# A change to a kernel

A Trainium2 kernel in Tile for eight cores. Each change is traced through the code before it is run; then its result is given, and at the end why.

## The inputs

From the reference program:

~~~python
D_MODEL = 1024
BATCH = 1
SEQ = 256
DEPTH = 1
RG_WIDTH = D_MODEL
RG_BLOCKS = 8
RG_CONV = 4
RG_C = 8.0
SG_WIDTH = D_MODEL
SG_GROUPS = 8
SG_CHUNK = 128
ATT_HEADS = 8
HEAD_DIM = D_MODEL // ATT_HEADS
ATT_WIDTH = ATT_HEADS * HEAD_DIM
MOBA_BLOCK = 256
MOBA_TOPK = 3
Q_CHUNK = 16
D_FF = 3 * D_MODEL
FFN_CONV = 3
LN_EPS = 1e-5
DEEPNORM_ALPHA = (2 * DEPTH) ** 0.25
DEEPNORM_BETA = (8 * DEPTH) ** -0.25
NEG = -1e30
IN_WIDTHS = (RG_WIDTH, RG_WIDTH, SG_WIDTH, SG_WIDTH, ATT_WIDTH, ATT_WIDTH, ATT_WIDTH,
             D_MODEL, D_MODEL, D_MODEL)
D_IN = sum(IN_WIDTHS)
IN_SPLITS = tuple(sum(IN_WIDTHS[:i]) for i in range(1, len(IN_WIDTHS)))
kernel_name = "hybrid_rglru_gmlp_moba_deepnorm"
_first_inputs = setup_float32
_narrow_inputs = setup_float32
~~~

The reference program's inputs, by name, type and shape, before any split over the cores:

~~~text
x: bfloat16 [1, 256, 1024]
w_in: bfloat16 [1, 1024, 10240]
conv_rg_w: bfloat16 [1, 4, 1024]
conv_rg_b: bfloat16 [1, 1024]
w_rgate: bfloat16 [1, 8, 128, 128]
b_rgate: bfloat16 [1, 1024]
w_igate: bfloat16 [1, 8, 128, 128]
b_igate: bfloat16 [1, 1024]
lru_lambda: bfloat16 [1, 1024]
sgu_ln_g: bfloat16 [1, 1024]
sgu_ln_b: bfloat16 [1, 1024]
w_spatial: bfloat16 [1, 8, 128, 128]
b_spatial: bfloat16 [1, 8, 128]
w_out: bfloat16 [1, 1024, 1024]
ln_mix_g: bfloat16 [1, 1024]
ln_mix_b: bfloat16 [1, 1024]
w_ffn_up: bfloat16 [1, 1024, 6144]
conv_ffn_w: bfloat16 [1, 3, 3072]
conv_ffn_b: bfloat16 [1, 3072]
w_ffn_down: bfloat16 [1, 3072, 1024]
ln_ffn_g: bfloat16 [1, 1024]
ln_ffn_b: bfloat16 [1, 1024]
~~~

## The kernel

This version passes the check below.

~~~python
from concourse import bass, mybir
F32 = mybir.dt.float32
BF = mybir.dt.bfloat16
ACT = mybir.ActivationFunctionType
OP = mybir.AluOpType
GROUPS = [list(range(8))]
ALPHA = 2.0 ** 0.25
EPS = 1e-5
SCALE = 128.0 ** -0.5
NEG = -1e30
SV, Q, K, AX, V, SU, AG, GA, GS, GM = 3, 4, 5, 0, 6, 2, 1, 7, 8, 9
LOAD_ORDER = (SV, AX, Q, K, V, SU, AG, GA, GS, GM)
def input_shard_spec():
    ax = ("core_a", "core_b", "hbm")
    return {
        "w_rgate": (None, ax, None, None),
        "w_igate": (None, ax, None, None),
        "w_spatial": (None, ax, None, None),
        "b_spatial": (None, ax, None),
        "conv_rg_w": (None, None, ax),
        "conv_rg_b": (None, ax),
        "b_rgate": (None, ax),
        "b_igate": (None, ax),
        "lru_lambda": (None, ax),
        "sgu_ln_g": (None, ax),
        "sgu_ln_b": (None, ax),
        "w_out": (None, None, ax),
        "conv_ffn_w": (None, None, ax),
        "conv_ffn_b": (None, ax),
        "w_ffn_down": (None, ax, None),
    }
def kernel(tc, ins, outs):
    nc = tc.nc
    E = mybir.EngineType
    with (
        tc.sbuf_pool(name="sb", bufs=1) as sb,
        tc.psum_pool(name="pp", bufs=1) as pp,
    ):
        def P(n, shape=(128, 512), dt=F32):
            return pp.tile(list(shape), dt, name=f"P{n}", tag=f"P{n}")
        def S(name, shape, dt=BF):
            return sb.tile(list(shape), dt, name=name, tag=name)
        stat_all = S("stat_all", [128, 8, 12], F32)
        mer_all = [S(f"mer_all{i}", [128, 8, 128]) for i in range(2)]
        z_all = [S("z_all0", [128, 8, 130]), S("z_all1", [128, 8, 128])]
        zst_all = [S(f"zst_all{i}", [128, 8, 2], F32) for i in range(2)]
        rc = [S(f"rc{i}", [128, 1024]) for i in range(2)]
        fin_all = [S(f"fin_all{i}", [64, 8, 256]) for i in range(2)]
        with tc.collective(
            replica_groups=GROUPS,
            shared_outs=[t[:] for t in (stat_all, *mer_all, *zst_all, *rc, *fin_all)]
            + [t[:, :, 0:128] for t in z_all],
            sems=9,
        ) as cc:
            with tc.manual_schedule(engines={E.PE, E.Activation, E.DVE, E.Pool, E.SP}):
                body(tc, nc, ins, outs, cc, cc.sems, P, S, stat_all, mer_all, z_all, zst_all, rc, fin_all)
def body(tc, nc, ins, outs, cc, sem, P, S, stat_all, mer_all, z_all, zst_all, rc, fin_all):
    ins = {k: v[:] for k, v in ins.items()}
    ve, sc, gp, pe, sy = nc.vector, nc.scalar, nc.gpsimd, nc.tensor, nc.sync
    AXX = mybir.AxisListType.X
    def bcast(dst, src, s, pat, kind="repeat"):
        return cc.remote_dma_broadcast_einops(dst, src, remote_sem=s, **{kind: pat})
    x_sb = S("x_sb", [128, 2, 1024])
    xin = ins["x"][0].rearrange("(i p) c -> p i c", p=128)
    sy.dma_start(out=x_sb[:, 0], in_=xin[:, 0])
    sc.dma_start(out=x_sb[:, 1], in_=xin[:, 1])
    pid_s = sy.partition_id()
    win = ins["w_in"][0].rearrange("(k p) (g c) -> p k g c", p=128, g=10)
    w = {g: S(f"w{g}", [128, 8, 128]) for g in LOAD_ORDER}
    def after(inst, *earlier):
        for e in earlier:
            tc.add_manual_dep(inst.ins, e.ins.name, mybir.DependencyInfo(
                mybir.DependencyClass.Sync, mybir.DependencyReason.DATA), reason="load order")
    def load_w(g, *earlier):
        after(sy.dma_start(out=w[g][:], in_=win[:, :, g, bass.ds(pid_s * 128, 128)]), *earlier)
    vecA = S("vecA", [5, 128])
    vecB = S("vecB", [3, 128])
    vec2 = S("vec2", [30, 128])
    wri = S("wri", [128, 2, 128])
    sc.dma_start(out=vecA[4:5], in_=ins["lru_lambda"])
    sc.dma_start(out=vecA[0:4], in_=ins["conv_rg_w"][0])
    for g in LOAD_ORDER[:3]:
        load_w(g)
    wsrc = S("wsrc", [128, 512])
    ve.memset(wsrc[:], 0.0)
    ident = S("ident", [128, 128])
    ve.memset(ident[:], 1.0)
    gp.affine_select(out=ident[:], in_=ident[:], pattern=[[-1, 128]], compare_op=OP.is_equal,
                     fill=0.0, base=0, channel_multiplier=1)
    gp.dma_start(out=vecB[0:1, :], in_=ins["conv_rg_b"])
    gp.dma_start(out=vecB[1:2, :], in_=ins["b_rgate"])
    gp.dma_start(out=vecB[2:3, :], in_=ins["b_igate"])
    gp.dma_start(out=wri[:, 0], in_=ins["w_rgate"][0, 0])
    gp.dma_start(out=wri[:, 1], in_=ins["w_igate"][0, 0])
    cmask = S("cmask", [128, 128])
    ve.memset(cmask[:], 0.0)
    gp.affine_select(out=cmask[:], in_=cmask[:], pattern=[[-1, 128]], compare_op=OP.is_ge,
                     fill=NEG, base=0, channel_multiplier=1)
    triu = S("triu", [128, 128])
    ve.memset(triu[:], 1.0)
    gp.affine_select(out=triu[:], in_=triu[:], pattern=[[1, 128]], compare_op=OP.is_ge,
                     fill=0.0, base=0, channel_multiplier=-1)
    wsp = S("wsp", [128, 128])
    gp.dma_start(out=wsp[:], in_=ins["w_spatial"][0, 0])
    bs_row = S("bs_row", [1, 128])
    gp.dma_start(out=bs_row[:], in_=ins["b_spatial"][0])
    gp.dma_start(out=vec2[28:29, :], in_=ins["sgu_ln_g"])
    gp.dma_start(out=vec2[29:30, :], in_=ins["sgu_ln_b"])
    gp.dma_start(out=vec2[0:9, :], in_=ins["conv_ffn_w"][0].rearrange("t (m c) -> (t m) c", c=128))
    gp.dma_start(out=vec2[9:12, :], in_=ins["conv_ffn_b"].rearrange("o (m c) -> (o m) c", c=128))
    gp.dma_start(out=vec2[12:20, :], in_=ins["ln_mix_g"].rearrange("o (m c) -> (o m) c", c=128))
    gp.dma_start(out=vec2[20:28, :], in_=ins["ln_mix_b"].rearrange("o (m c) -> (o m) c", c=128))
    scr = S("scr", [128, 1], F32)
    one = S("one", [128, 1], F32)
    ve.memset(one[:], 0.5)
    def table(f):
        sc.activation(scr[:], one[:], f)
    table(ACT.Softplus)
    warm_ps = P(7)
    def warm(n):
        for _ in range(n):
            pe.matmul(warm_ps[:], wsrc[:, 0:128], wsrc[:], start=True, stop=True)
    warm(6)
    ones_r = S("ones_r", [1, 128])
    ve.memset(ones_r[:], 1.0)
    ones_m = S("ones_m", [128, 128])
    ve.memset(ones_m[:], 1.0)
    mhalf = S("mhalf", [128, 1], F32)
    ve.memset(mhalf[:], -0.5)
    xpad = S("xpad", [128, 259])
    ve.memset(xpad[:, 0:3], 0.0)
    hpad = S("hpad", [128, 3, 258])
    ve.memset(hpad[:, :, 0:2], 0.0)
    sel = S("sel", [128, 4, 16, 4])
    ve.memset(sel[:], 0.0)
    zop = [S(f"zop{i}", [128, 8, 16, 4]) for i in range(2)]
    for i in range(2):
        ve.memset(zop[i][:], 0.0)
    inv = S("inv", [128, 1])
    ve.memset(inv[:], 1.0 / 1024)
    epsc = S("epsc", [128, 1], F32)
    ve.memset(epsc[:], EPS)
    pid_v = ve.partition_id()
    identf = S("identf", [128, 128], F32)
    ve.tensor_copy(identf[:], ident[:])
    s16 = S("s16", [128, 16])
    with nc.allow_low_precision("exact 0/1 sums"):
        ve.tensor_reduce(s16[:], ident[:].rearrange("p (r t) -> p t r", t=16), AXX, OP.add)
    for q in range(4):
        ve.tensor_copy(sel[:, q, :, q], s16[:])
    b16 = S("b16", [64, 16], F32)
    ve.tensor_reduce(b16[:], ident[0:64, 0:64].rearrange("p (t q) -> p t q", q=4), AXX, OP.add)
    blk = S("blk", [64, 16, 4], F32)
    ve.tensor_scalar(blk[:], b16[:].unsqueeze(2).broadcast_to([64, 16, 4]), 1.0 / 1024, None, OP.mult)
    selo = S("selo", [128, 16, 4], F32)
    ve.tensor_copy(selo[:], identf[:, bass.ds(pid_v * 16, 16)].unsqueeze(2).broadcast_to([128, 16, 4]))
    xT = S("xT", [128, 8, 256])
    for i in range(2):
        tp = P(i, [128, 8, 128], BF)
        for k in range(8):
            pe.transpose(tp[:, k], x_sb[:, i, k * 128:(k + 1) * 128], ident[:])
        xt_done = ve.tensor_copy(xT[:, 0:4, i * 128:(i + 1) * 128], tp[:, 0:4])
        sc.copy(xT[:, 4:8, i * 128:(i + 1) * 128], tp[:, 4:8])
    load_w(LOAD_ORDER[3], xt_done)
    load_w(LOAD_ORDER[4])
    row4 = S("row4", [4, 4, 256])
    for n, nm in enumerate(("ln_mix_g", "ln_mix_b", "ln_ffn_g", "ln_ffn_b")):
        sy.dma_start(out=row4[:, n], in_=ins[nm].rearrange("o (q c) -> (o q) c", q=4))
    vA = P(2, [128, 6], BF)
    pe.transpose(vA[:, 0:5], vecA[:], ident[0:5, 0:5])
    vca = S("vca", [128, 5], F32)
    ve.tensor_copy(vca[:], vA[:, 0:5])
    sp = S("sp", [128, 1], F32)
    sc.activation(sp[:], vca[:, 4:5], ACT.Softplus, scale=-1.0)
    table(ACT.Gelu_apprx_tanh)
    sp4 = S("sp4", [128, 2], F32)
    ve.tensor_scalar(sp4[:, 0:1], sp[:], 4.0, None, OP.mult)
    ve.tensor_scalar(sp4[:, 1:2], sp[:], -4.0, None, OP.mult)
    dg = S("dg", [128, 4, 128])
    for k in range(4):
        ve.tensor_scalar(dg[:, k], ident[:], vca[:, k:k + 1], None, OP.mult)
    def proj(g, bank):
        ps = P(bank, [128, 256])
        for k in range(8):
            pe.matmul(ps[:], w[g][:, k], xT[:, k], start=(k == 0), stop=(k == 7))
        return ps
    def proj_tok(g, bank):
        ps = P(bank, [128, 2, 128])
        for i in range(2):
            for k in range(8):
                pe.matmul(ps[:, i], xT[:, k, i * 128:(i + 1) * 128], w[g][:, k], start=(k == 0), stop=(k == 7))
        return ps
    svps = proj_tok(SV, 6)
    sv = S("sv", [128, 2, 128], F32)
    sc.activation(sv[:], svps[:], ACT.Gelu_apprx_tanh)
    table(ACT.Exp)
    stat = S("stat", [128, 12], F32)
    for i in range(2):
        st_done = ve.bn_stats(stat[:, i * 6:(i + 1) * 6], sv[:, i])
    for g in LOAD_ORDER[5:]:
        load_w(g, *((st_done,) if g == LOAD_ORDER[5] else ()))
    inc = bcast(stat_all[:], stat[:], sem[0], "R p f -> S p R f")
    cc.wait_inc(sem[0], inc, acquire=[stat_all[:]])
    warm(2)
    ps = proj(AX, 4)
    ve.tensor_copy(xpad[:, 3:259], ps[:])
    vB = P(2, [128, 4], BF)
    pe.transpose(vB[:, 0:3], vecB[:], ident[0:3, 0:3])
    warm(1)
    cps = P(5, [128, 256])
    for k in range(4):
        pe.matmul(cps[:], dg[:, k], xpad[:, k:k + 256], start=(k == 0), stop=(k == 3))
    vcb = S("vcb", [128, 3], F32)
    ve.tensor_copy(vcb[:], vB[:, 0:3])
    xc = S("xc", [128, 256])
    ve.tensor_scalar(xc[:], cps[:], vcb[:, 0:1], None, OP.add)
    hb = S("hb", [128, 2], F32)
    ve.tensor_scalar(hb[:], vcb[:, 1:3], 0.5, None, OP.mult)
    ps = proj(Q, 0)
    qT = S("qT", [128, 256])
    sc.mul(qT[:], ps[:], SCALE)
    rg = P(6, [128, 2, 256])
    for j in range(2):
        pe.matmul(rg[:, j], wri[:, j], xc[:], start=True, stop=True)
    th = S("th", [128, 2, 256], F32)
    for j in range(2):
        sc.activation(th[:, j], rg[:, j], ACT.Tanh, bias=hb[:, j:j + 1], scale=0.5)
    a_t = S("a_t", [128, 256], F32)
    sc.activation(a_t[:], th[:, 0], ACT.Exp, bias=sp4[:, 1:2], scale=sp4[:, 1:2])
    tz = S("tz", [128, 256], F32)
    sc.activation(tz[:], th[:, 0], ACT.Tanh, bias=sp4[:, 0:1], scale=sp4[:, 0:1])
    wps = P(2, [128, 128], BF)
    pe.transpose(wps[:], wsp[:], ident[:])
    wT = S("wT", [128, 128])
    ve.tensor_mul(wT[:], wps[:], triu[:])
    ax_own = S("ax_own", [128, 256], F32)
    ve.tensor_scalar(ax_own[:].unsqueeze(1), xT[:, bass.ds(pid_v, 1), :], ALPHA, None, OP.mult)
    ps = proj(K, 1)
    kT = S("kT", [128, 256])
    ve.tensor_copy(kT[:], ps[:])
    ix = S("ix", [128, 256], F32)
    ve.scalar_tensor_tensor(ix[:], th[:, 1], 1.0, xc[:], OP.add, OP.mult)
    rps = P(3, [128, 2, 128])
    pe.matmul(rps[:, 0], ones_m[:], wT[:], start=True, stop=True)
    pe.matmul(rps[:, 1], ones_r[:], bs_row[:], start=True, stop=True)
    lgs = []
    for i in range(2):
        n = 128 * (i + 1)
        lg = P((2, 4)[i], [128, 256])
        pe.matmul(lg[:, n - 128:n], ident[:], cmask[:], start=True, stop=False, skip_group_check=True)
        lgs.append(lg)
    for i in range(2):
        n = 128 * (i + 1)
        if i:
            pe.matmul(lgs[i][:, 0:128], qT[:, 128:256], kT[:, 0:128], start=False, stop=False, skip_group_check=True)
        pe.matmul(lgs[i][:, n - 128:n], qT[:, i * 128:(i + 1) * 128], kT[:, n - 128:n], start=False, stop=True,
                  skip_group_check=True)
    nmax = S("nmax", [128, 2], F32)
    rsum = S("rsum", [128, 2], F32)
    rinv = S("rinv", [128, 2], F32)
    p = [S(f"p{i}", [128, 128 * (i + 1)]) for i in range(2)]
    pn = [S(f"pn{i}", [128, 128 * (i + 1)]) for i in range(2)]
    asq = S("asq", [128, 256], F32)
    om = S("om", [128, 256], F32)
    for i in range(2):
        n = 128 * (i + 1)
        ve.tensor_reduce(nmax[:, i:i + 1], lgs[i][:, 0:n], AXX, OP.max, negate=True)
        if i == 0:
            ve.tensor_mul(asq[:], a_t[:], a_t[:])
        else:
            ve.scalar_tensor_tensor(om[:], asq[:], 1.0, tz[:], OP.add, OP.mult)
        sc.activation(p[i][:], lgs[i][:, 0:n], ACT.Exp, bias=nmax[:, i:i + 1], accum_out=rsum[:, i:i + 1])
    sq = S("sq", [128, 256], F32)
    table(ACT.Sqrt)
    sc.activation(sq[:], om[:], ACT.Sqrt)
    table(ACT.Gelu_apprx_tanh)
    mv = S("mv", [128, 2, 2], F32)
    sview = stat_all[:].rearrange("p r (i s) -> p i r s", i=2)
    for i in range(2):
        ve.bn_aggr(mv[:, i], sview[:, i])
    ve.tensor_scalar(mv[:, :, 1], mv[:, :, 1], EPS, None, OP.add)
    rs = S("rs", [128, 2], F32)
    gp.tensor_tensor(rs[:], mv[:, :, 1], mhalf[:].broadcast_to([128, 2]), OP.pow)
    for i in range(2):
        ve.reciprocal(rinv[:, i:i + 1], rsum[:, i:i + 1])
        ve.tensor_scalar(pn[i][:], p[i][:], rinv[:, i:i + 1], None, OP.mult)
    ps = proj_tok(V, 5)
    v_sb = S("v_sb", [128, 2, 128])
    ve.tensor_copy(v_sb[:], ps[:])
    supS = proj(SU, 0)
    su = S("su", [128, 256])
    sc.activation(su[:], supS[:], ACT.Gelu_apprx_tanh)
    tps = P(1, [128, 3, 128], BF)
    pT = S("pT", [128, 3, 128])
    for blkno, (i, j) in enumerate(((0, 0), (1, 0), (1, 1))):
        pe.transpose(tps[:, blkno], pn[i][:, j * 128:(j + 1) * 128], ident[:])
    ve.tensor_copy(pT[:], tps[:])
    vn = S("vn", [128, 2, 128])
    for i in range(2):
        ve.tensor_scalar(vn[:, i], sv[:, i], mv[:, i, 0:1], rs[:, i:i + 1], OP.subtract, OP.mult)
    u_t = S("u_t", [128, 256], F32)
    ve.tensor_mul(u_t[:], sq[:], ix[:])
    h_t = S("h_t", [128, 256], F32)
    ve.tensor_tensor_scan(h_t[:], a_t[:], u_t[:], 0.0, OP.mult, OP.add)
    vps2 = P(4, [128, 30], BF)
    pe.transpose(vps2[:], vec2[:], ident[0:30, 0:30])
    vc2 = S("vc2", [128, 30], F32)
    ve.tensor_copy(vc2[:], vps2[:])
    agps = proj(AG, 5)
    ga = S("ga", [128, 256])
    sc.activation(ga[:], agps[:], ACT.Gelu_apprx_tanh)
    rsb = S("rsb", [128, 128], F32)
    bsb = S("bsb", [128, 128], F32)
    ve.tensor_copy(bsb[:], rps[:, 1])
    ve.scalar_tensor_tensor(rsb[:], rps[:, 0], vc2[:, 29:30], bsb[:], OP.mult, OP.add)
    yps = P(2, [128, 256])
    pe.matmul(yps[:, 0:128], v_sb[:, 0], pT[:, 0], start=True, stop=True)
    pe.matmul(yps[:, 128:256], v_sb[:, 0], pT[:, 1], start=True, stop=False)
    pe.matmul(yps[:, 128:256], v_sb[:, 1], pT[:, 2], start=False, stop=True)
    sps = P(6, [128, 256])
    for i in range(2):
        pe.matmul(sps[:, i * 128:(i + 1) * 128], vn[:, i], wT[:], start=True, stop=True)
    ym = S("ym", [128, 256])
    ve.tensor_copy(ym[:], yps[:])
    ys = S("ys", [128, 2, 128])
    for i in range(2):
        ve.scalar_tensor_tensor(ys[:, i], sps[:, i * 128:(i + 1) * 128], vc2[:, 28:29], rsb[:], OP.mult, OP.add)
    ys2 = S("ys2", [128, 256])
    ve.tensor_mul(ys2[:], ys[:].rearrange("p i c -> p (i c)"), su[:])
    ya = S("ya", [128, 256])
    ve.scalar_tensor_tensor(ya[:], h_t[:], 0.5, ga[:], OP.mult, OP.mult)
    gaps = proj(GA, 1)
    tgA = S("tgA", [128, 256])
    sc.activation(tgA[:], gaps[:], ACT.Tanh, scale=0.5)
    mA = S("mA", [128, 256])
    ve.scalar_tensor_tensor(mA[:], tgA[:], 1.0, ya[:], OP.add, OP.mult)
    gsps = proj(GS, 2)
    tgS = S("tgS", [128, 256])
    sc.activation(tgS[:], gsps[:], ACT.Tanh, scale=0.5)
    mS = S("mS", [128, 256])
    ve.scalar_tensor_tensor(mS[:], tgS[:], 1.0, ys2[:], OP.add, OP.mult)
    m01 = S("m01", [128, 256])
    ve.tensor_add(m01[:], mA[:], mS[:])
    half = lambda t, i: t[:, i * 128:(i + 1) * 128]
    tgM = S("tgM", [128, 256])
    mM = S("mM", [128, 256])
    mer = S("mer", [128, 256])
    incs = []
    for i in range(2):
        gmps = P((0, 3)[i], [128, 128])
        for k in range(8):
            pe.matmul(gmps[:], w[GM][:, k], xT[:, k, i * 128:(i + 1) * 128], start=(k == 0), stop=(k == 7))
        sc.activation(half(tgM, i), gmps[:], ACT.Tanh, scale=0.5)
        ve.scalar_tensor_tensor(half(mM, i), half(tgM, i), 1.0, half(ym, i), OP.add, OP.mult)
        mer_done = ve.tensor_add(half(mer, i), half(m01, i), half(mM, i))
        incs.append(bcast(mer_all[i][:], half(mer, i), sem[1 + i], "R p f -> S p R f"))
    for i in range(2):
        cc.wait_inc(sem[1 + i], incs[i], acquire=[mer_all[i][:]])
    wo = S("wo", [128, 8, 128])
    sy.dma_start(out=wo[:], in_=ins["w_out"][0].rearrange("(k p) c -> p k c", p=128))
    wup = S("wup", [128, 2, 8, 384])
    wupd = ins["w_ffn_up"][0].rearrange("(k p) (g c) -> p g k c", p=128, g=2)
    def load_up(g, k, *earlier):
        after(sy.dma_start(out=wup[:, g, k:k + 2], in_=wupd[:, g, k:k + 2, bass.ds(pid_s * 384, 384)]), *earlier)
    for k in (0, 2, 4):
        load_up(0, k)
    load_up(0, 6, mer_done)
    dgf = S("dgf", [128, 9, 128])
    for k in range(9):
        sc.activation(dgf[:, k], ident[:], ACT.Copy, scale=vc2[:, k:k + 1])
    ve.tensor_copy(z_all[0][:, :, 128], vc2[:, 12:20])
    ve.tensor_copy(z_all[0][:, :, 129], vc2[:, 20:28])
    g_own = S("g_own", [128, 2], F32)
    ve.tensor_copy(g_own[:, 0:1], vc2[:, bass.ds(pid_v + 12, 1)])
    ve.tensor_scalar(g_own[:, 1:2], g_own[:, 0:1], 0.5, None, OP.mult)
    axg = S("axg", [128, 256], F32)
    ve.tensor_scalar(axg[:], ax_own[:], g_own[:, 0:1], None, OP.mult)
    oneh = S("oneh", [4, 16, 4])
    ve.tensor_copy(oneh[:], ident[0:4, 0:4].unsqueeze(1).broadcast_to([4, 16, 4]))
    rows = {}
    for n in range(2):
        rps4 = P(5 + n, [64, 2, 256])
        pe.matmul(rps4[:], oneh[:].rearrange("p t q -> p (t q)"), row4[:, 2 * n:2 * n + 2], start=True, stop=True)
        for j, nm in enumerate((("ln_mix_g", "ln_mix_b"), ("ln_ffn_g", "ln_ffn_b"))[n]):
            rows[nm] = S("row_" + nm, [64, 256], F32)
            sc.mul(rows[nm][:], rps4[:, j], ALPHA if nm == "ln_mix_b" else 1.0)
    warm(3)
    mps = [P(i, [128, 128]) for i in range(2)]
    for i in range(2):
        for k in range(8):
            pe.matmul(mps[i][:], wo[:, k], mer_all[i][:, k], start=(k == 0), stop=(k == 7))
    z = S("z", [128, 256])
    gz = S("gz", [128, 256])
    zsq = S("zsq", [128, 256])
    zst = S("zst", [128, 2, 2], F32)
    incs = [0, 0]
    for i in range(2):
        z_done = ve.scalar_tensor_tensor(half(gz, i), mps[i][:], g_own[:, 1:2], half(axg, i), OP.mult, OP.add)
        incs[i] += bcast(z_all[i][:, :, 0:128], half(gz, i), sem[3 + i], "R p f -> S p R f")
        ve.scalar_tensor_tensor(half(z, i), mps[i][:], 0.5, half(ax_own, i), OP.mult, OP.add)
        ve.tensor_mul(half(zsq, i), half(z, i), half(z, i))
    for i in range(2):
        zps = P(2 + i, [128, 2])
        for j, t in enumerate((z, zsq)):
            pe.matmul(zps[:, j:j + 1], half(t, i), inv[:], start=True, stop=True)
        ve.tensor_copy(zst[:, i], zps[:])
        incs[i] += bcast(zst_all[i][:], zst[:, i], sem[3 + i], "R p f -> S p R f")
    warm(3)
    load_up(1, 0, z_done)
    load_up(1, 2)
    load_up(1, 4)
    load_up(1, 6)
    wd = S("wd", [128, 3, 1024])
    sy.dma_start(out=wd[:], in_=ins["w_ffn_down"][0].rearrange("(k p) c -> p k c", p=128))
    for i in range(2):
        cc.wait_inc(sem[3 + i], incs[i], acquire=[z_all[i][:, :, 0:128], zst_all[i][:]])
    cols = (130, 128)
    G = [P(2 * i, [128, 3, cols[i]]) for i in range(2)]
    U = [None] * 2
    fold = [S(f"fold{g}", [2, 3, 128]) for g in range(2)]
    def up(g, i, mis=range(3)):
        if g and mis[0] == 0:
            U[i] = P(2 * i + 1, [128, 3, cols[i]])
        for mi in mis:
            for k in range(8):
                pe.matmul((G, U)[g][i][:, mi], wup[:, g, k, mi * 128:(mi + 1) * 128], z_all[i][:, k],
                          start=(mi == 0 and k == 0), stop=False, skip_group_check=True)
    sbc = [S(f"sbc{g}", [128, 3, 2]) for g in range(2)]
    def rows_a(g):
        ve.tensor_copy(sbc[g][:], (G, U)[g][0][:, :, 128:130])
    def rows_b(g):
        rp = P(5 + g, [2, 3, 128], BF)
        for mi in range(3):
            pe.transpose(rp[:, mi], sbc[g][:, mi], ident[:])
        sc.copy(fold[g][:], rp[:])
    mr = S("mr", [2, 2, 128])
    rstd = S("rstd", [128, 2, 128], F32)
    def close(g, i):
        for mi in range(3):
            pe.matmul((G, U)[g][i][:, mi, 0:128], fold[g][:, mi], mr[:, i], start=False, stop=True,
                      skip_group_check=True)
    sm = S("sm", [128, 2, 2], F32)
    nr = S("nr", [128, 2, 2], F32)
    var = S("var", [128, 2, 1], F32)
    cm = S("cm", [128, 2, 2])
    cr = S("cr", [128, 2, 128], F32)
    def stats_a(i):
        ve.tensor_reduce(sm[:, i], zst_all[i][:].rearrange("p r s -> p s r"), AXX, OP.add)
        ve.tensor_scalar(nr[:, i, 0:1], sm[:, i, 0:1], -1.0, None, OP.mult)
        ve.tensor_scalar(sm[:, i, 1:2], sm[:, i, 1:2], EPS, None, OP.add)
        ve.scalar_tensor_tensor(var[:, i], sm[:, i, 0:1], nr[:, i, 0:1], sm[:, i, 1:2], OP.mult, OP.add)
        gp.tensor_tensor(nr[:, i, 1:2], var[:, i], mhalf[:], OP.pow)
    def own(i):
        for q in range(4):
            ve.tensor_copy(zop[i][:, 2 * q:2 * q + 2, :, q], z_all[i][:, 2 * q:2 * q + 2, bass.ds(pid_v * 16, 16)])
    def stats_b(i):
        ve.tensor_copy(cr[:, i], nr[:, i, 1:2].broadcast_to([128, 128]))
        ve.tensor_copy(cm[:, i, 0:1], nr[:, i, 0:1])
        ve.tensor_mul(cm[:, i, 1:2], var[:, i], nr[:, i, 1:2])
    def stats_c(i):
        bp = P(7, [128, 128])
        pe.matmul(bp[:], cr[:, i], identf[:], start=True, stop=True)
        bm = P(4, [2, 128])
        pe.matmul(bm[:], cm[:, i], ident[:], start=True, stop=True)
        ve.tensor_copy(rstd[:, i], bp[:])
        sc.copy(mr[:, i], bm[:])
    zT = [None] * 2
    osp = [None] * 2
    def own_rows(i):
        zT[i] = P((5, 7)[i], [64, 256])
        for k in range(8):
            pe.matmul(zT[i][:, (k % 2) * 128:(k % 2 + 1) * 128], zop[i][:, k].rearrange("p t q -> p (t q)"), ident[:],
                      start=(k == 0), stop=(k >= 6), skip_group_check=True)
        osp[i] = P(6, [64, 2])
        pe.matmul(osp[i][:], selo[:].rearrange("p t q -> p (t q)"), nr[:, i], start=True, stop=True)
    act = S("act", [128, 3, 2, 128])
    ge = S("ge", [128, 2, 3, 128])
    ur = S("ur", [128, 2, 3, 128])
    rb = lambda i: rstd[:, i].unsqueeze(1).broadcast_to([128, 3, 128])
    def pad(i):
        ve.tensor_mul(hpad[:, :, 2 + i * 128:130 + i * 128], G[i][:, :, 0:128], rb(i))
    def conv(i):
        cps = P(4, [128, 3, 128])
        for mi in range(3):
            for t in range(3):
                pe.matmul(cps[:, mi], dgf[:, t * 3 + mi], hpad[:, mi, t + i * 128:t + i * 128 + 128],
                          start=(t == 0), stop=(t == 2))
        for mi in range(3):
            sc.activation(ge[:, i, mi], cps[:, mi], ACT.Gelu_apprx_tanh, bias=vc2[:, 9 + mi:10 + mi])
    def scale_u(i):
        ve.tensor_mul(ur[:, i], U[i][:, :, 0:128], rb(i))
    def mul_up(i):
        for mi in range(3):
            ve.tensor_mul(act[:, mi, i], ge[:, i, mi], ur[:, i, mi])
    up(0, 0)
    stats_a(0)
    stats_a(1)
    rows_a(0)
    stats_b(0)
    own(0)
    up(0, 1, (0,))
    rows_b(0)
    up(0, 1, (1,))
    stats_c(0)
    stats_b(1)
    own(1)
    up(0, 1, (2,))
    close(0, 0)
    pad(0)
    stats_c(1)
    up(1, 0, (0,))
    close(0, 1)
    conv(0)
    pad(1)
    up(1, 0, (1, 2))
    rows_a(1)
    conv(1)
    rows_b(1)
    up(1, 1, (0, 1))
    close(1, 0)
    scale_u(0)
    up(1, 1, (2,))
    mul_up(0)
    close(1, 1)
    scale_u(1)
    mul_up(1)
    part = [S(f"part{i}", [128, 1024]) for i in range(2)]
    yos = [S(f"yo{i}", [64, 256]) for i in range(2)]
    for i in range(2):
        dps = [P(2 * i + h) for h in range(2)]
        for mi in range(3):
            for h in range(2):
                pe.matmul(dps[h][:], act[:, mi, i], wd[:, mi, h * 512:(h + 1) * 512], start=(mi == 0), stop=(mi == 2))
        ve.tensor_copy(part[i][:, 0:512], dps[0][:])
        sc.copy(part[i][:, 512:1024], dps[1][:])
        own_rows(i)
        ost = S(f"ost{i}", [64, 2], F32)
        ve.tensor_copy(ost[:, 0:1], osp[i][:, 0:1])
        ve.tensor_scalar(ost[:, 1:2], osp[i][:, 1:2], ALPHA, None, OP.mult)
        yt = S(f"yt{i}", [64, 256], F32)
        ve.scalar_tensor_tensor(yt[:], rows["ln_mix_g"][:], ost[:, 0:1], zT[i][:], OP.mult, OP.add)
        ve.scalar_tensor_tensor(yos[i][:], yt[:], ost[:, 1:2], rows["ln_mix_b"][:], OP.mult, OP.add)
        incs[i] = bcast(rc[i][:], part[i][:], sem[5 + i], "R (S t) c -> S (R t) c", kind="rearrange")
    finc = [0, 0]
    fin = [S(f"fin{i}", [64, 256]) for i in range(2)]
    od = outs[0][0].rearrange("(i r t) (q c) -> i (t q) r c", i=2, r=8, q=4)
    fos, mes, r2s, m2s = [None] * 2, [None] * 2, [None] * 2, [None] * 2
    def norm_a(i):
        cc.wait_inc(sem[5 + i], incs[i], acquire=[rc[i][:]])
        fo = fos[i] = P((4, 5)[i], [64, 256])
        pe.matmul(fo[:], ident[0:64, 0:64], yos[i][:], start=True, stop=False, skip_group_check=True)
        for q in range(4):
            pe.matmul(fo[:], sel[:, q].rearrange("p t q -> p (t q)"), rc[i][:, q * 256:(q + 1) * 256],
                      start=False, stop=(q == 3), skip_group_check=True)
        me = mes[i] = S(f"me{i}", [64, 2], F32)
        fsq = S(f"fsq{i}", [64, 256])
        sc.activation(fsq[:], fo[:], ACT.Square, accum_out=me[:, 1:2])
        ve.tensor_reduce(me[:, 0:1], fo[:], AXX, OP.add)
    def norm_b(i):
        sps2 = P((6, 7)[i], [64, 2])
        pe.matmul(sps2[:], blk[:].rearrange("p t q -> p (t q)"), mes[i][:], start=True, stop=True)
        m2 = m2s[i] = S(f"m2{i}", [64, 2], F32)
        ve.tensor_copy(m2[:], sps2[:])
        v2 = S(f"v2{i}", [64, 2], F32)
        ve.tensor_mul(v2[:, 0:1], m2[:, 0:1], m2[:, 0:1])
        ve.scalar_tensor_tensor(v2[:, 1:2], m2[:, 1:2], EPS, v2[:, 0:1], OP.add, OP.subtract)
        r2 = r2s[i] = S(f"r2{i}", [64, 1], F32)
        gp.tensor_tensor(r2[:], v2[:, 1:2], mhalf[0:64], OP.pow)
    n2 = [S(f"n2{i}", [64, 256], F32) for i in range(2)]
    def norm_c(i):
        ve.scalar_tensor_tensor(n2[i][:], fos[i][:], m2s[i][:, 0:1], rows["ln_ffn_g"][:], OP.subtract, OP.mult)
    def norm_d(i):
        ve.scalar_tensor_tensor(fin[i][:], n2[i][:], r2s[i][:], rows["ln_ffn_b"][:], OP.mult, OP.add)
        finc[i] = bcast(fin_all[i][:], fin[i][:], sem[7 + i], "R p f -> S p R f")
    norm_a(0)
    norm_b(0)
    norm_c(0)
    norm_a(1)
    norm_d(0)
    norm_b(1)
    norm_c(1)
    norm_d(1)
    for i in range(2):
        cc.wait_inc(sem[7 + i], finc[i], acquire=[fin_all[i][:]])
        (sy if i == 0 else sc).dma_start(out=od[i], in_=fin_all[i][:])
~~~

## The check

Each version is built for the chip and then run in the instruction-level simulator with its race detector on. The run must end, and the outputs must be finite and agree with the reference within bounds. A version can fail by a data race, a semaphore race, a deadlock, NaN or inf, wrong values, a read of memory that it has not written, or a refusal by the build. The simulator fills memory that was never written with NaN and refuses most reads of bytes that still belong to an earlier tile. Tile gives a tile its slot at its first write; tiles of one tag take their slots in the order in which the code first writes them, while other ready work may be reordered; a deadlock over slots is found when the kernel is built. The race detector takes semaphore waits and drains, with what follows from them, as order. Queue order serves between TensorE's matmuls and transposes, except in the row-tile case below; on another engine it does not order a compute instruction's write after an earlier compute instruction's read, whatever the distance. It also counts as data races, when nothing orders them, two engines on one PSUM bank and 32-partition quadrant, reads included; two matmuls from different row tiles of one tiling mode into one bank and quadrant; and two Pool instructions in which different Q7 cores both read or both write the same 16 partitions, the cores being counted from each operand's start partition. A wait on an engine's compute instruction covers its earlier compute instructions. Most reads of SBUF or PSUM bytes last written under another tensor's name are refused, padding included.

## Change 1, to the kernel above

~~~diff
--- before.py
+++ after.py
@@ -50,7 +50,7 @@
             replica_groups=GROUPS,
             shared_outs=[t[:] for t in (stat_all, *mer_all, *zst_all, *rc, *fin_all)]
             + [t[:, :, 0:128] for t in z_all],
-            sems=9,
+            sems=11,
         ) as cc:
             with tc.manual_schedule(engines={E.PE, E.Activation, E.DVE, E.Pool, E.SP}):
                 body(tc, nc, ins, outs, cc, cc.sems, P, S, stat_all, mer_all, z_all, zst_all, rc, fin_all)
@@ -322,18 +322,20 @@
         pe.matmul(sps[:, i * 128:(i + 1) * 128], vn[:, i], wT[:], start=True, stop=True)
     ym = S("ym", [128, 256])
     ve.tensor_copy(ym[:], yps[:])
+    ya = S("ya", [128, 256])
+    ve.scalar_tensor_tensor(ya[:], h_t[:], 0.5, ga[:], OP.mult, OP.mult)
     ys = S("ys", [128, 2, 128])
     for i in range(2):
         ve.scalar_tensor_tensor(ys[:, i], sps[:, i * 128:(i + 1) * 128], vc2[:, 28:29], rsb[:], OP.mult, OP.add)
     ys2 = S("ys2", [128, 256])
     ve.tensor_mul(ys2[:], ys[:].rearrange("p i c -> p (i c)"), su[:])
-    ya = S("ya", [128, 256])
-    ve.scalar_tensor_tensor(ya[:], h_t[:], 0.5, ga[:], OP.mult, OP.mult)
     gaps = proj(GA, 1)
     tgA = S("tgA", [128, 256])
     sc.activation(tgA[:], gaps[:], ACT.Tanh, scale=0.5)
     mA = S("mA", [128, 256])
     ve.scalar_tensor_tensor(mA[:], tgA[:], 1.0, ya[:], OP.add, OP.mult)
+    oneh = S("oneh", [4, 16, 4])
+    ve.tensor_copy(oneh[:], ident[0:4, 0:4].unsqueeze(1).broadcast_to([4, 16, 4]))
     gsps = proj(GS, 2)
     tgS = S("tgS", [128, 256])
     sc.activation(tgS[:], gsps[:], ACT.Tanh, scale=0.5)
@@ -356,6 +358,13 @@
         incs.append(bcast(mer_all[i][:], half(mer, i), sem[1 + i], "R p f -> S p R f"))
     for i in range(2):
         cc.wait_inc(sem[1 + i], incs[i], acquire=[mer_all[i][:]])
+    rows = {}
+    for n in range(2):
+        rps4 = P(5 + n, [64, 2, 256])
+        pe.matmul(rps4[:], oneh[:].rearrange("p t q -> p (t q)"), row4[:, 2 * n:2 * n + 2], start=True, stop=True)
+        for j, nm in enumerate((("ln_mix_g", "ln_mix_b"), ("ln_ffn_g", "ln_ffn_b"))[n]):
+            rows[nm] = S("row_" + nm, [64, 256], F32)
+            sc.mul(rows[nm][:], rps4[:, j], ALPHA if nm == "ln_mix_b" else 1.0)
     wo = S("wo", [128, 8, 128])
     sy.dma_start(out=wo[:], in_=ins["w_out"][0].rearrange("(k p) c -> p k c", p=128))
     wup = S("wup", [128, 2, 8, 384])
@@ -375,16 +384,7 @@
     ve.tensor_scalar(g_own[:, 1:2], g_own[:, 0:1], 0.5, None, OP.mult)
     axg = S("axg", [128, 256], F32)
     ve.tensor_scalar(axg[:], ax_own[:], g_own[:, 0:1], None, OP.mult)
-    oneh = S("oneh", [4, 16, 4])
-    ve.tensor_copy(oneh[:], ident[0:4, 0:4].unsqueeze(1).broadcast_to([4, 16, 4]))
-    rows = {}
-    for n in range(2):
-        rps4 = P(5 + n, [64, 2, 256])
-        pe.matmul(rps4[:], oneh[:].rearrange("p t q -> p (t q)"), row4[:, 2 * n:2 * n + 2], start=True, stop=True)
-        for j, nm in enumerate((("ln_mix_g", "ln_mix_b"), ("ln_ffn_g", "ln_ffn_b"))[n]):
-            rows[nm] = S("row_" + nm, [64, 256], F32)
-            sc.mul(rows[nm][:], rps4[:, j], ALPHA if nm == "ln_mix_b" else 1.0)
-    warm(3)
+    warm(5)
     mps = [P(i, [128, 128]) for i in range(2)]
     for i in range(2):
         for k in range(8):
@@ -393,18 +393,21 @@
     gz = S("gz", [128, 256])
     zsq = S("zsq", [128, 256])
     zst = S("zst", [128, 2, 2], F32)
+    incz = [0, 0]
     incs = [0, 0]
     for i in range(2):
         z_done = ve.scalar_tensor_tensor(half(gz, i), mps[i][:], g_own[:, 1:2], half(axg, i), OP.mult, OP.add)
-        incs[i] += bcast(z_all[i][:, :, 0:128], half(gz, i), sem[3 + i], "R p f -> S p R f")
+        incz[i] = bcast(z_all[i][:, :, 0:128], half(gz, i), sem[3 + i], "R p f -> S p R f")
         ve.scalar_tensor_tensor(half(z, i), mps[i][:], 0.5, half(ax_own, i), OP.mult, OP.add)
-        ve.tensor_mul(half(zsq, i), half(z, i), half(z, i))
-    for i in range(2):
+        sc.activation(half(zsq, i), half(z, i), ACT.Square)
         zps = P(2 + i, [128, 2])
         for j, t in enumerate((z, zsq)):
             pe.matmul(zps[:, j:j + 1], half(t, i), inv[:], start=True, stop=True)
-        ve.tensor_copy(zst[:, i], zps[:])
-        incs[i] += bcast(zst_all[i][:], zst[:, i], sem[3 + i], "R p f -> S p R f")
+        sc.copy(zst[:, i], zps[:])
+        if i == 0:
+            table(ACT.Sqrt)
+    for i in range(2):
+        incs[i] = bcast(zst_all[i][:], zst[:, i], sem[9 + i], "R p f -> S p R f")
     warm(3)
     load_up(1, 0, z_done)
     load_up(1, 2)
@@ -412,8 +415,10 @@
     load_up(1, 6)
     wd = S("wd", [128, 3, 1024])
     sy.dma_start(out=wd[:], in_=ins["w_ffn_down"][0].rearrange("(k p) c -> p k c", p=128))
-    for i in range(2):
-        cc.wait_inc(sem[3 + i], incs[i], acquire=[z_all[i][:, :, 0:128], zst_all[i][:]])
+    cc.wait_inc(sem[3], incz[0], acquire=[z_all[0][:, :, 0:128]])
+    cc.wait_inc(sem[9], incs[0], acquire=[zst_all[0][:]])
+    cc.wait_inc(sem[4], incz[1], acquire=[z_all[1][:]])
+    cc.wait_inc(sem[10], incs[1], acquire=[zst_all[1][:]])
     cols = (130, 128)
     G = [P(2 * i, [128, 3, cols[i]]) for i in range(2)]
     U = [None] * 2
@@ -442,21 +447,24 @@
     sm = S("sm", [128, 2, 2], F32)
     nr = S("nr", [128, 2, 2], F32)
     var = S("var", [128, 2, 1], F32)
+    sd = S("sd", [128, 2, 1], F32)
     cm = S("cm", [128, 2, 2])
     cr = S("cr", [128, 2, 128], F32)
     def stats_a(i):
         ve.tensor_reduce(sm[:, i], zst_all[i][:].rearrange("p r s -> p s r"), AXX, OP.add)
         ve.tensor_scalar(nr[:, i, 0:1], sm[:, i, 0:1], -1.0, None, OP.mult)
-        ve.tensor_scalar(sm[:, i, 1:2], sm[:, i, 1:2], EPS, None, OP.add)
         ve.scalar_tensor_tensor(var[:, i], sm[:, i, 0:1], nr[:, i, 0:1], sm[:, i, 1:2], OP.mult, OP.add)
-        gp.tensor_tensor(nr[:, i, 1:2], var[:, i], mhalf[:], OP.pow)
+        sc.activation(sd[:, i], var[:, i], ACT.Sqrt, bias=epsc[:])
+        if i:
+            table(ACT.Gelu_apprx_tanh)
     def own(i):
         for q in range(4):
             ve.tensor_copy(zop[i][:, 2 * q:2 * q + 2, :, q], z_all[i][:, 2 * q:2 * q + 2, bass.ds(pid_v * 16, 16)])
     def stats_b(i):
+        ve.reciprocal(nr[:, i, 1:2], sd[:, i])
         ve.tensor_copy(cr[:, i], nr[:, i, 1:2].broadcast_to([128, 128]))
         ve.tensor_copy(cm[:, i, 0:1], nr[:, i, 0:1])
-        ve.tensor_mul(cm[:, i, 1:2], var[:, i], nr[:, i, 1:2])
+        ve.tensor_copy(cm[:, i, 1:2], sd[:, i])
     def stats_c(i):
         bp = P(7, [128, 128])
         pe.matmul(bp[:], cr[:, i], identf[:], start=True, stop=True)
@@ -494,36 +502,36 @@
             ve.tensor_mul(act[:, mi, i], ge[:, i, mi], ur[:, i, mi])
     up(0, 0)
     stats_a(0)
-    stats_a(1)
     rows_a(0)
     stats_b(0)
-    own(0)
+    stats_a(1)
     up(0, 1, (0,))
     rows_b(0)
+    stats_c(0)
     up(0, 1, (1,))
-    stats_c(0)
-    stats_b(1)
-    own(1)
-    up(0, 1, (2,))
     close(0, 0)
     pad(0)
+    stats_b(1)
+    up(0, 1, (2,))
     stats_c(1)
     up(1, 0, (0,))
+    conv(0)
     close(0, 1)
-    conv(0)
     pad(1)
+    own(0)
     up(1, 0, (1, 2))
     rows_a(1)
     conv(1)
     rows_b(1)
-    up(1, 1, (0, 1))
+    up(1, 1, (0,))
     close(1, 0)
     scale_u(0)
-    up(1, 1, (2,))
+    up(1, 1, (1, 2))
     mul_up(0)
     close(1, 1)
     scale_u(1)
     mul_up(1)
+    own(1)
     part = [S(f"part{i}", [128, 1024]) for i in range(2)]
     yos = [S(f"yo{i}", [64, 256]) for i in range(2)]
     for i in range(2):
@@ -533,6 +541,9 @@
                 pe.matmul(dps[h][:], act[:, mi, i], wd[:, mi, h * 512:(h + 1) * 512], start=(mi == 0), stop=(mi == 2))
         ve.tensor_copy(part[i][:, 0:512], dps[0][:])
         sc.copy(part[i][:, 512:1024], dps[1][:])
+        incs[i] = bcast(rc[i][:], part[i][:], sem[5 + i], "R (S t) c -> S (R t) c", kind="rearrange")
+    table(ACT.Sqrt)
+    for i in range(2):
         own_rows(i)
         ost = S(f"ost{i}", [64, 2], F32)
         ve.tensor_copy(ost[:, 0:1], osp[i][:, 0:1])
@@ -540,43 +551,49 @@
         yt = S(f"yt{i}", [64, 256], F32)
         ve.scalar_tensor_tensor(yt[:], rows["ln_mix_g"][:], ost[:, 0:1], zT[i][:], OP.mult, OP.add)
         ve.scalar_tensor_tensor(yos[i][:], yt[:], ost[:, 1:2], rows["ln_mix_b"][:], OP.mult, OP.add)
-        incs[i] = bcast(rc[i][:], part[i][:], sem[5 + i], "R (S t) c -> S (R t) c", kind="rearrange")
     finc = [0, 0]
     fin = [S(f"fin{i}", [64, 256]) for i in range(2)]
     od = outs[0][0].rearrange("(i r t) (q c) -> i (t q) r c", i=2, r=8, q=4)
     fos, mes, r2s, m2s = [None] * 2, [None] * 2, [None] * 2, [None] * 2
     def norm_a(i):
         cc.wait_inc(sem[5 + i], incs[i], acquire=[rc[i][:]])
-        fo = fos[i] = P((4, 5)[i], [64, 256])
-        pe.matmul(fo[:], ident[0:64, 0:64], yos[i][:], start=True, stop=False, skip_group_check=True)
-        for q in range(4):
-            pe.matmul(fo[:], sel[:, q].rearrange("p t q -> p (t q)"), rc[i][:, q * 256:(q + 1) * 256],
-                      start=False, stop=(q == 3), skip_group_check=True)
-        me = mes[i] = S(f"me{i}", [64, 2], F32)
+        fo = fos[i] = [P(b, [64, 2, 128]) for b in ((0, 1), (4, 5))[i]]
+        for h in range(2):
+            for q in range(4):
+                pe.matmul(fo[h][:, 0], sel[:, q].rearrange("p t q -> p (t q)"),
+                          rc[i][:, q * 256 + h * 128:q * 256 + (h + 1) * 128], start=(q == 0), stop=False,
+                          skip_group_check=True)
+            pe.matmul(fo[h][:, 0], ident[0:64, 0:64], half(yos[i], h), start=False, stop=True, skip_group_check=True)
+        me = mes[i] = S(f"me{i}", [64, 2, 2], F32)
         fsq = S(f"fsq{i}", [64, 256])
-        sc.activation(fsq[:], fo[:], ACT.Square, accum_out=me[:, 1:2])
-        ve.tensor_reduce(me[:, 0:1], fo[:], AXX, OP.add)
+        for h in range(2):
+            sc.activation(half(fsq, h), fo[h][:, 0], ACT.Square, accum_out=me[:, h, 1:2])
+            ve.tensor_reduce(me[:, 1 - h, 0:1], fo[1 - h][:, 0], AXX, OP.add)
     def norm_b(i):
-        sps2 = P((6, 7)[i], [64, 2])
-        pe.matmul(sps2[:], blk[:].rearrange("p t q -> p (t q)"), mes[i][:], start=True, stop=True)
-        m2 = m2s[i] = S(f"m2{i}", [64, 2], F32)
-        ve.tensor_copy(m2[:], sps2[:])
-        v2 = S(f"v2{i}", [64, 2], F32)
-        ve.tensor_mul(v2[:, 0:1], m2[:, 0:1], m2[:, 0:1])
-        ve.scalar_tensor_tensor(v2[:, 1:2], m2[:, 1:2], EPS, v2[:, 0:1], OP.add, OP.subtract)
-        r2 = r2s[i] = S(f"r2{i}", [64, 1], F32)
-        gp.tensor_tensor(r2[:], v2[:, 1:2], mhalf[0:64], OP.pow)
+        m2 = m2s[i] = P((6, 7)[i], [64, 2])
+        for h in range(2):
+            pe.matmul(m2[:], blk[:].rearrange("p t q -> p (t q)"), mes[i][:, h], start=(h == 0), stop=(h == 1))
+        v2 = S(f"v2{i}", [64, 4], F32)
+        ve.tensor_copy(v2[:, 0:1], m2[:, 0:1])
+        ve.scalar_tensor_tensor(v2[:, 1:2], v2[:, 0:1], v2[:, 0:1], m2[:, 1:2], OP.mult, OP.subtract)
+        sc.activation(v2[:, 2:3], v2[:, 1:2], ACT.Sqrt, bias=epsc[0:64], scale=-1.0)
+        ve.reciprocal(v2[:, 3:4], v2[:, 2:3])
+        r2s[i] = v2[:, 3:4]
+        m2s[i] = v2[:, 0:1]
     n2 = [S(f"n2{i}", [64, 256], F32) for i in range(2)]
     def norm_c(i):
-        ve.scalar_tensor_tensor(n2[i][:], fos[i][:], m2s[i][:, 0:1], rows["ln_ffn_g"][:], OP.subtract, OP.mult)
+        for h in range(2):
+            ve.scalar_tensor_tensor(half(n2[i], h), fos[i][h][:, 0], m2s[i], half(rows["ln_ffn_g"], h), OP.subtract, OP.mult)
     def norm_d(i):
-        ve.scalar_tensor_tensor(fin[i][:], n2[i][:], r2s[i][:], rows["ln_ffn_b"][:], OP.mult, OP.add)
+        ve.scalar_tensor_tensor(fin[i][:], n2[i][:], r2s[i], rows["ln_ffn_b"][:], OP.mult, OP.add)
         finc[i] = bcast(fin_all[i][:], fin[i][:], sem[7 + i], "R p f -> S p R f")
+    warm(2)
     norm_a(0)
     norm_b(0)
     norm_c(0)
+    warm(2)
+    norm_d(0)
     norm_a(1)
-    norm_d(0)
     norm_b(1)
     norm_c(1)
     norm_d(1)
~~~

### Trace

1. Hunks in order.
 - `sems=9` becomes `sems=11`.
 - `ya` moves ahead of `ys`.
 - `oneh` moves to just after `mA`.
 - `rows` (banks P5, P6) moves to just after the `mer_all` waits.
 - `warm(3)` becomes `warm(5)`, writing `warm_ps` on tag P7.
 - `incz` and `incs` split the z and zst broadcasts over sem[3+i] and sem[9+i]; `zsq` and the `zst` copy move to ScalarE; a Sqrt table call is added.
 - There are four waits instead of two, one acquiring `z_all[1][:]`.
 - `stats_a`/`stats_b`: new `sd` [128,2,1], Sqrt with `epsc`, then a reciprocal into `nr`.
 - The order of stats, up, close, pad, conv and own changes.
 - The rc broadcast moves ahead of `own_rows`; a Sqrt table call is added.
 - `norm_a` uses two tiles per half (P0, P1, then P4, P5); `me` is [64,2,2]; `m2` stays in PSUM (P6, P7); `v2` is [64,4].
 - `warm(2)` is added twice among the norms, and `norm_d(0)` precedes `norm_a(1)`.

2. Semaphores. Can a wait be met by a different increment? sem[3] and sem[4] each get one broadcast (`incz[i] = bcast(...)`), and sem[9] and sem[10] each get one zst broadcast. sem[5..8] keep their rc and fin uses. The highest index, 10, fits in 11. Each wait names the count returned by its own broadcast, so the split leaves no shared count. `z_all[1]` has shape [128,8,128], so `z_all[1][:]` equals its shared `[:, :, 0:128]`.

3. Moved `ya`, `oneh`, `rows`. `h_t` and `ga` are written before the new place of `ya`. `oneh` reads `ident`, written near the start. `rows` reads `oneh` and `row4`, both written earlier. For its banks, P5 last held `agps`, read by the `ga` activation, and P6 held `sps`, read by the two `ys` operations; both reads stand earlier in the code. This closes.

4. z statistics. ScalarE Square reads `z` and writes `zsq`; `zps` takes P2, then P3, and `sc.copy` drains each. The earlier holders were `gsps` on P2 and `gmps` of i=1 on P3, both read by Tanh beforehand. `mps` on P0 and P1 is read by VectorE before `G[0]` and `U[0]` take those banks.

5. Is the new variance right? `var` = sm0·(−sm0) + sm1, without EPS. `sd` = Sqrt(var + 1e-5) through `bias=epsc[:]`, and `epsc` is memset early. `nr[:, i, 1:2]` = 1/sd. The old `cm[..., 1:2]` was (var+eps)·(var+eps)^−0.5, which equals `sd`, now copied directly. `osp` reads `nr` after `stats_b(i)`. The values agree.

6. New order of the up stage. `close(0,0)` needs `mr[:, 0]` and `fold[0]`, from `stats_c(0)` and `rows_b(0)`, both earlier. `conv(0)` reads hpad columns 0..129 (t + 0..127, t up to 2); `pad(0)` writes 2..129 and the memset writes 0..1. `conv(1)` reads 128..257, after `pad(1)`. Bank P4 passes from bm(0) to bm(1), conv(0), conv(1), each drained by ScalarE before the next. `own(1)` precedes `own_rows(1)`. No cycle appears here.

7. Norm arithmetic. `fo[h]` opens with start at q=0 and closes with the identity product of `yos`. The halves are columns h·128 of each 256-column quarter, matching `half(yos[i], h)`. `m2` accumulates both halves, so the mean is the sum over 1024. v2[1] = mean² − E[x²] = −var; Sqrt(−1·(−var) + eps) is the deviation, then reciprocal. That VectorE operation has one PSUM tensor input, m2; the other two operands are in SBUF. The PSUM page of the Trainium skill allows at most one tensor input from PSUM, so it is legal.

8. Can the two engines meet in a `fo` bank? At h=0 ScalarE reads fo[0] and VectorE fo[1]; at h=1 they swap. fo[0] and fo[1] are separate tiles in separate banks, and Tile adds waits for same-bank pairs within a tensor. Closed.

9. P7 with the added `warm(2)` calls. `warm_ps = P(7)` runs once, and `warm` writes that same tile: `pe.matmul(warm_ps[:], ...)`. The pool has `bufs=1` and tag `P7`, so one slot. First writes on P7 in code order: `warm_ps` at `warm(6)`; `bp` in `stats_c(0)`; `bp` in `stats_c(1)`; `zT[1]` in `own_rows(1)`; `m2s[1]` in `norm_b(1)`. Before the change, the last use of `warm_ps` was the `warm(3)` ahead of the z waits, before the first `bp`. Now `warm(2)` stands just before `norm_a(0)` and again after `norm_c(0)`, behind `bp` and `zT[1]`.

10. Can the old tile be written again once `bp` has the slot? A tile is released only after all its accessors, and the late warm matmuls are accessors of `warm_ps`. So `bp` of `stats_c(0)` cannot receive the P7 slot until the last `warm(2)` has run. Both are TensorE instructions, and `tc.manual_schedule(engines={E.PE, ...})` covers that queue, so the late warm comes behind `pe.matmul(bp[:], ...)`. `bp` waits for the release, and the release waits for an instruction queued behind `bp`.

11. Does something let the late warm go earlier? Its inputs are only `wsrc`, so a free scheduler might hoist it; listing PE as manually scheduled speaks against this. Even the data chain blocks the rest: `norm_a(0)` needs `part`, `act` and `rstd`, which needs `bp`. No second `P(7)` for warming is created anywhere in the diff.

12. Weighing. Semaphores, arithmetic, moved reads and bank traffic hold as traced. The P7 cycle arises from tile lifetimes and TensorE's manually scheduled order, on every run, and would be met while the schedule is built, before any value is computed. A hoisted warm or a builder that ties slots differently is the remaining doubt. The forecast is a slot deadlock: `bp` in `stats_c(0)` waiting on `warm_ps`, whose last uses come after it.

Verdict before the run: it deadlocks (chance of passing: 4 in 100).

### Result

The version deadlocked.

~~~text
concourse.bass_interp.DeadlockException: Deadlock detected!
Tile P7_697 (needed by I-698, InstMatmult from kernel.py::470) is waiting for a slot of tag 'P7' (without tag= or offset=, a tile's tag is its name) of pool 'pp' (bufs=1); all of that tag's slots are held by P7_172.
If the tiles on a line above must be live at the same time, raise bufs= for their tag or give some of them another tag.
Core 0, ins I-700, InstMatmult from kernel.py::472 deadlocked waiting for instruction I-698, InstMatmult from kernel.py::470 to start in instruction I-700
Core 0, ins I-701, InstTensorCopy from kernel.py::473 deadlocked waiting for instruction I-698, InstMatmult from kernel.py::470 to complete in instruction I-701
Core 0, ins I-702, InstTensorCopy from kernel.py::474 deadlocked waiting for instruction I-700, InstMatmult from kernel.py::472 to complete in instruction I-702
Core 0, ins I-703, InstMatmult from kernel.py::431 deadlocked waiting for instruction I-700, InstMatmult from kernel.py::472 to start in instruction I-703
Core 0, ins I-704, InstMatmult from kernel.py::431 deadlocked waiting for instruction I-703, InstMatmult from kernel.py::431 to start in instruction I-704
Core 0, ins I-705, InstMatmult from kernel.py::431 deadlocked waiting for instruction I-704, InstMatmult from kernel.py::431 to start in instruction I-705
Core 0, ins I-709, InstMatmult from kernel.py::431 deadlocked waiting for instruction I-708, InstMatmult from concourse/kernel
~~~

## Trying a fix

Step 10 found it: `P7_697`, the `bp` needed by I-698 at line 470, waits for the slot held by `P7_172`, which is `warm_ps`. A repair can end that tile before `bp`; a fresh tile per `warm` call keeps both late `warm(2)` calls.

~~~diff
--- before.py
+++ after.py
@@ -117,6 +117,6 @@
         sc.activation(scr[:], one[:], f)
     table(ACT.Softplus)
-    warm_ps = P(7)
     def warm(n):
+        warm_ps = P(7)
         for _ in range(n):
             pe.matmul(warm_ps[:], wsrc[:, 0:128], wsrc[:], start=True, stop=True)
~~~

Each warming tile now has all its accessors inside one call, so `bp` finds P7 released. The first late tile waits for the VectorE read of `zT[1]`, queued without need of later TensorE work; `m2s[1]` follows the second. P7 stays one bank, and every call writes the tile it creates. The remaining risk is a fault in the reordered norms or statistics that the deadlock hid; their bank orders and sums trace clean. Chance of passing: 88 in 100.

The patched version passed the check.

The run confirms that one fresh tile per `warm` call, the only edit, cures the fault; the patched version was not run on a chip. It keeps all of change 1. In it the first late `warm(2)`, and `norm_a(0)` queued behind it on TensorE, wait for the VectorE read of `zT[1]`, which belongs to the second half. The run does not isolate the reordered norms or statistics.

## Why change 1 failed

The deciding rule is Tile's, and the message states its outcome: a tile holds its slot until its last accessor has run, and tag `P7` of pool `pp` has `bufs=1`.

The kernel before change 1 also has a single `warm_ps = P(7)`. Its last use there, the `warm(3)` ahead of the z waits, precedes the first `bp`, so the slot came free in time.

On a chip. The build stops while the instructions are being ordered, so no program exists and nothing reaches a chip.

The trace in hindsight. The forecast was right, and by the real cause. Step 9 decided it by listing the first writes on `P7` and finding the late `warm(2)` calls behind `bp` and `zT[1]`; step 10 turned that into the cycle.

Step 11 rested partly on a guess about `tc.manual_schedule` and hoisting. The result settles that doubt: the late warm matmuls did not get ahead of `bp`. The semaphore, arithmetic and bank steps (2 to 8) are not tested by this build stop; the patched version leaves the lines they trace as they are and passed.

To carry over. When a change adds a later use of a tile created once at the top under a `bufs=1` tag, list every tile of that tag first written between the old last use and the new one; each needs the slot that the new use keeps held.
